# A change to a kernel

A Trainium2 kernel in Tile for eight cores. Each change is traced through the code before it is run; then its result is given, and at the end why.

## The inputs

From the reference program:

~~~python
D_MODEL = 2048
BATCH = 1
SEQ = 512
DEPTH = 1
CHUNK = 64
Q_BLOCK = 128
HEAD_DIM = 64
N_HEADS_DIFF = D_MODEL // (4 * HEAD_DIM)
N_HEADS_SB = D_MODEL // (4 * HEAD_DIM)
N_HEADS_CH = D_MODEL // (4 * HEAD_DIM)
DIFF_WIDTH = N_HEADS_DIFF * 2 * HEAD_DIM
SB_WIDTH = N_HEADS_SB * HEAD_DIM
CH_WIDTH = N_HEADS_CH * HEAD_DIM
MIX_WIDTH = DIFF_WIDTH + SB_WIDTH + CH_WIDTH
QKV_WIDTH = 3 * MIX_WIDTH
LEFT_CHUNKS = 8
BAND = (LEFT_CHUNKS + 1) * CHUNK
MAX_REL = 128
N_REL = (CHUNK - 1) + MAX_REL + 1
D_FF = 5632
CONV_WIDTH = 3
NORM_EPS = 1e-6
SUBLN_EPS = 1e-5
kernel_name = 'hybrid_chunk_causal_diff_sb_band_encoder'
_drawn_inputs = setup_float32
def setup_float32(seed: int = 0) -> dict:
    key = jax.random.key(0)
    ks = jax.random.split(key, 20)
    def nrm(k, shape, scale):
        return jax.random.normal(k, shape, jnp.float32) * scale
    def gain(k, shape):
        return 1.0 + nrm(k, shape, 0.05)
    return {
        'x': nrm(ks[0], (BATCH, SEQ, D_MODEL), 1.0),
        'attn_norm': gain(ks[1], (DEPTH, D_MODEL)),
        'w_qkv': nrm(ks[2], (DEPTH, D_MODEL, QKV_WIDTH), D_MODEL ** -0.5),
        'lambda_q1': nrm(ks[3], (DEPTH, HEAD_DIM), 0.1),
        'lambda_k1': nrm(ks[4], (DEPTH, HEAD_DIM), 0.1),
        'lambda_q2': nrm(ks[5], (DEPTH, HEAD_DIM), 0.1),
        'lambda_k2': nrm(ks[6], (DEPTH, HEAD_DIM), 0.1),
        'diff_subln': gain(ks[7], (DEPTH, 2 * HEAD_DIM)),
        'sb_norm': gain(ks[8], (DEPTH, N_HEADS_SB, HEAD_DIM)),
        'rel_bias': nrm(ks[9], (DEPTH, N_HEADS_CH, N_REL), 0.2),
        'ch_norm': gain(ks[10], (DEPTH, N_HEADS_CH, HEAD_DIM)),
        'w_o': nrm(ks[11], (DEPTH, MIX_WIDTH, D_MODEL), MIX_WIDTH ** -0.5),
        'ffn_norm': gain(ks[12], (DEPTH, D_MODEL)),
        'w_gate': nrm(ks[13], (DEPTH, D_MODEL, D_FF), D_MODEL ** -0.5),
        'w_up': nrm(ks[14], (DEPTH, D_MODEL, D_FF), D_MODEL ** -0.5),
        'conv_w': nrm(ks[15], (DEPTH, CONV_WIDTH, D_FF), CONV_WIDTH ** -0.5),
        'conv_b': nrm(ks[16], (DEPTH, D_FF), 0.02),
        'w_down': nrm(ks[17], (DEPTH, D_FF, D_MODEL), D_FF ** -0.5),
        'final_norm': gain(ks[18], (D_MODEL,)),
    }
def setup_float32(seed=0):
    import zlib
    import numpy as np
    out = dict(_drawn_inputs(seed))
    spreads = {}
    factors = {'lambda_q1': 4.379,
     'lambda_k1': 3.175,
     'lambda_q2': 64.0,
     'sb_norm': 2.939,
     'ch_norm': 2.73,
     'conv_b': 6.856,
     'diff_subln': 4.242,
     'ffn_norm': 3.115}
    for name, (base, spread) in spreads.items():
        noise = np.random.default_rng([zlib.crc32(name.encode()), seed]).standard_normal(out[name].shape)
        drawn = base * np.exp(spread * noise) if base else spread * noise
        out[name] = jnp.asarray(drawn.astype(out[name].dtype))
    for name, factor in factors.items():
        out[name] = (out[name] * factor).astype(out[name].dtype)
    return out
def setup_inputs():
    return {k: jnp.asarray(v).astype(jnp.bfloat16) for k, v in setup_float32(0).items()}
~~~

## The kernel

This version passes the check below. Parts that the changes do not touch are left out, as marked.

~~~python
import numpy as np
import concourse.bass as bass
from concourse import mybir
BF = mybir.dt.bfloat16
F32 = mybir.dt.float32
ACT = mybir.ActivationFunctionType
ALU = mybir.AluOpType
AX = mybir.AxisListType
GROUPS = [list(range(8))]
CORES = ("core_a", "core_b", "hbm")
NEG = -30000.0
def input_shard_spec():
    return {
        "w_o": (None, None, CORES),
        "w_gate": (None, None, CORES),
        "w_up": (None, None, CORES),
        "w_down": (None, None, CORES),
        "conv_w": (None, None, CORES),
        "conv_b": (None, CORES),
        "sb_norm": (None, CORES, None),
        "ch_norm": (None, CORES, None),
        "rel_bias": (None, CORES, None),
# ... lines 23 to 25 left out
def _alibi_table():
    p = np.arange(128)[:, None]
    j = np.arange(512)[None, :]
    dist = np.abs(p - j + 384).astype(np.float32)
    tab = np.stack([-(2.0 ** (-(h + 1))) * dist for h in range(8)]).astype(np.float32)
    mask = (j - 384) // 64 > p // 64
    tab = np.where(mask[None], np.float32(NEG), tab)
    return tab.reshape(8 * 128, 512)
class Timeline:
    def __init__(self):
        self.busy = []
    def reserve(self, at, dur):
        pos = 0
        for n, (b, e) in enumerate(self.busy):
            if at + dur <= b:
                pos = n
                break
            at = max(at, e)
        else:
            pos = len(self.busy)
        self.busy.insert(pos, (at, at + dur))
        return at + dur
def interleave(chains, banks, hop=0.2):
    now, free, events = 0.0, banks, {}
    engines = {e: Timeline() for e in "VAP"}
    live = [[g, 0.0, next(g)] for g in chains]
    while live:
        moved = True
        while moved:
            moved = False
            for c in list(live):
                while c[2] is not None and c[2][0] != "burst":
                    kind, arg = c[2][0], c[2][1]
                    if kind == "wait":
                        if arg not in events:
                            break
                        c[1] = max(c[1], events[arg])
                    elif kind == "take":
                        spare = c[2][3] if len(c[2]) > 2 and c[2][2] not in events else 0
                        if free < arg + spare or c[1] > now:
                            break
                        free -= arg
                        c[1] = now
                    elif kind == "give":
                        free += arg
                    elif kind == "set":
                        events[arg] = c[1] + (c[2][2] if len(c[2]) > 2 else 0.0)
                    elif kind == "ops":
                        last = None
                        for e, d in arg:
                            c[1] = engines[e].reserve(c[1] + (hop if e != last else 0.0), d)
                            last = e
                        c[1] += hop
                    c[2] = next(c[0], None)
                    moved = True
                if c[2] is None:
                    live.remove(c)
        if not live:
            break
        ready = [c for c in live if c[2][0] == "burst"]
        c = next((c for c in ready if c[1] <= now), None)
        if c is None:
            later = [c[1] for c in live if c[2][0] == "burst" or c[2][0] == "take" and c[1] > now]
            assert later, [c[2] for c in live]
            now = min(later)
            continue
        now = max(now, c[1]) + c[2][1]
        c[1] = now
        c[2] = next(c[0], None)
        if c[2] is None:
            live.remove(c)
def kernel(tc, ins, outs):
    nc = tc.nc
    PE, DVE, SC, PL, SP = nc.tensor, nc.vector, nc.scalar, nc.gpsimd, nc.sync
    pid = SP.partition_id()
    pid_g = PL.partition_id()
    out = outs[0][0]
    x = ins["x"][0]
    alibi_dram = nc.inline_tensor(_alibi_table(), name="alibi_table")
    relrow_dram = nc.dram_tensor("relrow_scratch", [1, 640], BF)
    SC.preload_act_table_set("natural_log_exp_and_others")
    P = tc.sbuf_pool(name="persist", bufs=1)
    pp = P.__enter__()
    psA_cm = tc.psum_pool(name="ps", bufs=1)
    ps = psA_cm.__enter__()
    def bank(shape, dt=F32, name="pb"):
        return ps.tile(shape, dt, tag="bank", bufs=8, name=name)
    wo = pp.tile([128, 16, 256], BF, name="wo")
    wgu = pp.tile([128, 16, 1408], BF, name="wgu")
    wd = pp.tile([128, 8, 5, 256], BF, name="wd")
    wd6 = pp.tile([128, 4, 256], BF, name="wd6")
    ygd = [pp.tile([128, 8, 256], BF, name=f"ygd{h}") for h in range(2)]
    ygs = [pp.tile([128, 8, 256], BF, name=f"ygs{h}") for h in range(2)]
    xg = [[pp.tile([128, 8, 256 + 4 * m], BF, name=f"xg{h}_{m}") for m in range(2)] for h in range(2)]
    x1T = pp.tile([128, 2, 512], BF, name="x1T")
    xsend = [[pp.tile([128, 256 + 4 * m], BF, name=f"xsend{h}_{m}") for m in range(2)] for h in range(2)]
    ph1_cm = tc.sbuf_pool(name="ph1", bufs=1)
    p1 = ph1_cm.__enter__()
    w1 = p1.tile([128, 16, 2, 3, 64], BF, name="w1")
    w2 = p1.tile([128, 16, 3, 128], BF, name="w2")
    wd_flat = wd[:].rearrange("p r t d -> p (r t d)")
    x0 = p1.tile([128, 2, 2048], BF, name="x0")
    xs = [x0[:], wd_flat[:, 0:4096].rearrange("p (b d) -> p b d", b=2)]
    hT = [p1.tile([128, 16, 256], BF, name=f"hT{h}") for h in range(2)]
    xcol = p1.tile([128, 4, 256], BF, name="xcol")
    ones_b = pp.tile([128, 128], BF, name="ones_b")
    DVE.memset(ones_b[:], 1.0)
    ones_f = pp.tile([128, 128], F32, name="ones_f")
    DVE.memset(ones_f[:], 1.0)
    ident_f = pp.tile([128, 128], F32, name="ident_f")
    PL.affine_select(out=ident_f[:], in_=ones_f[:], pattern=[[-1, 128]], compare_op=ALU.is_equal, fill=0.0, base=0, channel_multiplier=1)
    ident = pp.tile([128, 128], BF, name="ident")
    DVE.tensor_copy(ident[:], ident_f[:])
    anti = pp.tile([128, 128], BF, name="anti")
    PL.affine_select(out=anti[:], in_=ones_f[:], pattern=[[1, 128]], compare_op=ALU.is_equal, fill=0.0, base=-127, channel_multiplier=1)
    anti96 = pp.tile([96, 96], BF, name="anti96")
    PL.affine_select(out=anti96[:], in_=ones_f[0:96, 0:96], pattern=[[1, 96]], compare_op=ALU.is_equal, fill=0.0, base=-95, channel_multiplier=1)
    nones = pp.tile([128, 128], BF, name="nones")
    DVE.memset(nones[:], -1.0)
    negU = pp.tile([128, 128], BF, name="negU")
    PL.affine_select(out=negU[:], in_=nones[:], pattern=[[-1, 128]], compare_op=ALU.is_ge, fill=0.0, base=0, channel_multiplier=1)
    ones_d = pp.tile([128, 128], BF, name="ones_d")
    DVE.memset(ones_d[:], 1.0 / 128)
    ones_s = pp.tile([128, 128], BF, name="ones_s")
# ... lines 150 to 152 left out
    onec = pp.tile([128, 1], BF, name="onec")
    DVE.memset(onec[:], 1.0)
    nhalf = pp.tile([128, 2], F32, name="nhalf")
    DVE.memset(nhalf[:], -0.5)
    eps6 = pp.tile([128, 1], F32, name="eps6")
    DVE.memset(eps6[:], 1e-6)
    eps5 = pp.tile([128, 1], F32, name="eps5")
    DVE.memset(eps5[:], 1e-5)
    def load_x(h, c):
        SP.dma_start(
            out=xs[h][:, :, c * 512:(c + 1) * 512],
            in_=x[h * 256:(h + 1) * 256, c * 512:(c + 1) * 512].rearrange("(b p) d -> p b d", p=128),
        )
    wq = ins["w_qkv"][0]
    wq1 = wq[:, 3072:6144].rearrange("(k p) (s c) -> p k s c", p=128, c=512)
    wq2 = wq[:, 0:3072].rearrange("(k p) (s c) -> p k s c", p=128, c=1024)
    def load_w1(c):
        for k in range(4 * c, 4 * c + 4):
            SP.dma_start(out=w1[:, k].rearrange("p t s c -> p (t s) c"), in_=wq1[:, k, :, bass.ds(pid * 64, 64)])
    def load_w2(c):
        for k in range(4 * c, 4 * c + 4):
            SP.dma_start(out=w2[:, k], in_=wq2[:, k, :, bass.ds(pid * 128, 128)])
    grow = pp.tile([16, 128], BF, name="grow")
    SC.dma_start(out=grow[:], in_=ins["attn_norm"][0].rearrange("(k p) -> k p", p=128))
    relb = pp.tile([2, 96], BF, name="relb")
    SC.dma_start(out=relb[:], in_=ins["rel_bias"][0, 0].rearrange("(a p) -> a p", p=96))
    for c in range(4):
        load_x(0, c)
        load_x(1, c)
    for c in range(4):
        load_w1(c)
    for c in range(4):
        load_w2(c)
    alibi = pp.tile([128, 512], BF, name="alibi")
    PL.dma_start(out=alibi[:], in_=alibi_dram[bass.ds(pid_g * 128, 128), :])
    prow = pp.tile([31, 128], BF, name="prow")
    DVE.memset(prow[:], 0.0)
    PL.dma_start(out=prow[2:3, :], in_=ins["diff_subln"][0:1, :])
    PL.dma_start(out=prow[3:4, 0:64], in_=ins["sb_norm"][0, 0:1, :])
    PL.dma_start(out=prow[3:4, 64:128], in_=ins["ch_norm"][0, 0:1, :])
    lamv = pp.tile([128, 4, 64], BF, name="lamv")
    for i, n in enumerate(("lambda_q1", "lambda_k1", "lambda_q2", "lambda_k2")):
        PL.dma_start(out=lamv[:, i, :], in_=ins[n][0:1, :].broadcast_to([128, 64]))
    PL.dma_start(out=prow[4:6, :], in_=ins["ffn_norm"][0].rearrange("(a p) -> a p", p=128))
    for j in range(4):
        cv = ins["conv_w"][0, j, :] if j < 3 else ins["conv_b"][0, :]
        PL.dma_start(out=prow[6 + 5 * j:11 + 5 * j, :], in_=cv[0:640].rearrange("(t p) -> t p", p=128))
    PL.dma_start(out=prow[26:29, 0:64], in_=ins["conv_w"][0, :, 640:704])
    PL.dma_start(out=prow[29:30, 0:64], in_=ins["conv_b"][0:1, 640:704])
    gfin = pp.tile([128, 256], BF, name="gfin")
    PL.dma_start(out=gfin[:], in_=ins["final_norm"].rearrange("(o d) -> o d", o=1).broadcast_to([128, 256]))
    gcol_p = bank([128, 16], BF, name="gcol_p")
    PE.transpose(gcol_p[:], grow[:], ident[0:16, 0:16])
    gcol_f = pp.tile([128, 16], F32, name="gcol_f")
    DVE.tensor_copy(gcol_f[:], gcol_p[:])
    def cw(j, t, m):
        c = 6 + 5 * j + t if t < 5 else 26 + j
        return prm[0:m, c:c + 1]
    prm = pp.tile([128, 32], F32, name="prm")
    neglam = pp.tile([128, 1], F32, name="neglam")
    gy_f = pp.tile([128, 2], F32, name="gy_f")
    gffn_f = prm[:, 4:6]
    def lambda_column():
        lam2 = pp.tile([128, 2, 64], F32, name="lam2")
        DVE.tensor_tensor(lam2[:], lamv[:, 0:4:2, :], lamv[:, 1:4:2, :], ALU.mult)
        lams = pp.tile([128, 2], F32, name="lams")
        DVE.tensor_reduce(lams[:], lam2[:], AX.X, ALU.add)
        lame = pp.tile([128, 2], F32, name="lame")
        SC.activation(lame[:], lams[:], ACT.Exp)
        DVE.tensor_tensor(neglam[:], lame[:, 1:2], lame[:, 0:1], ALU.subtract)
        DVE.tensor_scalar(neglam[:], neglam[:], -0.2, None, ALU.add)
    def parameters(after, after2):
        prm_p = bank([128, 32], BF, name="prm_p")
        tp_ = PE.transpose(prm_p[:, 0:31], prow[:], ident[0:31, 0:31])
        tc.add_manual_dep(tp_.ins, after.ins.name, mybir.DependencyInfo(mybir.DependencyClass.NoSync, mybir.DependencyReason.DATA), reason="order")
        DVE.tensor_copy(prm[:, 0:31], prm_p[:, 0:31])
        DVE.tensor_scalar(gy_f[:, 0:1], prm[:, 2:3], 0.8, None, ALU.mult)
        DVE.tensor_copy(gy_f[:, 1:2], prm[:, 3:4])
    qbc = p1.tile([128, 2, 512], BF, name="qbc")
    qa = p1.tile([128, 2, 512], BF, name="qa")
# ... lines 233 to 235 left out
    kbc = p1.tile([128, 512], BF, name="kbc")
    ka = p1.tile([128, 512], BF, name="ka")
    vbc = p1.tile([128, 4, 2, 64], BF, name="vbc")
    va = p1.tile([128, 4, 128], BF, name="va")
    rb2 = [pp.tile([128, 256], F32, name=f"rb{h}") for h in range(2)]
    rst = [p1.tile([128, 2], F32, name=f"rst{h}") for h in range(2)]
    def broadcast_rows(pool, r, dst):
        rh = pool.tile([128, 2], BF, name="rh", tag="rh", bufs=2)
        DVE.tensor_copy(rh[:], r[:])
        parts = pool.tile([128, 2, 2], F32, name="rpt", tag="rpt", bufs=2)
        DVE.tensor_copy(parts[:, 0, :], rh[:])
        DVE.tensor_tensor(parts[:, 1, :], r[:], rh[:], ALU.subtract)
        dg = pool.tile([128, 2, 2, 128], BF, name="dgr", tag="dgr", bufs=1)
        for l in range(2):
            for b in range(2):
                DVE.tensor_scalar(dg[:, l, b, :], ident[:], parts[:, l, b:b + 1], None, ALU.mult)
        def finish():
            rp = bank([128, 256], name="rp")
            for l in range(2):
                PE.matmul(rp[:], ones_b[:], dg[:, l].rearrange("p b c -> p (b c)"), start=l == 0, stop=l == 1)
            DVE.tensor_copy(dst[:], rp[:])
        return finish
    def rms_x(h):
        ssq = p1.tile([128, 2], F32, name=f"ssq{h}")
        for b in range(2):
            SC.activation(wd_flat[:, 4096 + b * 2048:6144 + b * 2048], xs[h][:, b, :], ACT.Square, accum_out=ssq[:, b:b + 1])
        lg = p1.tile([128, 2], F32, name=f"lg{h}")
        SC.activation(lg[:], ssq[:], ACT.Ln, scale=1.0 / 2048, bias=eps6[:])
        SC.activation(rst[h][:], lg[:], ACT.Exp, scale=-0.5)
    def transpose_chunk(h, c):
        tp = bank([128, 4, 256], BF, name="tp")
        for j in range(4):
            for b in range(2):
                PE.transpose(tp[:, j, b * 128:(b + 1) * 128], xs[h][:, b, (4 * c + j) * 128:(4 * c + j + 1) * 128], ident[:])
        if h and c:
            for j in range(4):
                SC.activation(hT[h][:, 4 * c + j, :], tp[:, j, :], ACT.Copy, scale=gcol_f[:, 4 * c + j:4 * c + j + 1])
        else:
            DVE.tensor_tensor(hT[h][:, 4 * c:4 * c + 4, :], tp[:], gcol_f[:, 4 * c:4 * c + 4].unsqueeze(2).broadcast_to([128, 4, 256]), ALU.mult)
    def qk_steps(h, g, ks, qk):
        for k in ks:
            if g == 1:
                lq, lk = (w1[:, k, t, 0:2].rearrange("p s c -> p (s c)") for t in range(2))
            else:
                lq, lk = w2[:, k, 0, :], w2[:, k, 1, :]
            st, sp = k == 0, k == 15
            PE.matmul(qk[:, 0, :], lq, hT[h][:, k, :], start=st, stop=sp, skip_group_check=True)
            last = PE.matmul(qk[:, 1, :], lk, hT[h][:, k, :], start=False, stop=sp, skip_group_check=True)
        return last
    def v_steps(h, g, ks, vv):
        for k in ks:
            rv = w1[:, k, :, 2, :] if g == 1 else w2[:, k, 2, :]
            for b in range(2):
                PE.matmul(vv[:, 2 * h + b, :], hT[h][:, k, b * 128:(b + 1) * 128], rv, start=k == 0 and b == 0 and h == 0, stop=k == 15, skip_group_check=True)
    def qkv_evac(h, g, qk, vv):
        q, kk, v = (qbc, kbc, vbc) if g == 1 else (qa, ka, va)
        cs = slice(h * 256, h * 256 + 256)
        lo, hi = slice(0, 64), slice(64, 128)
        DVE.scalar_tensor_tensor(q[lo, 0, cs], qk[lo, 0, :], 0.125, rb2[h][lo], ALU.mult, ALU.mult)
        if g == 1:
            DVE.tensor_tensor(kk[lo, cs], qk[hi, 0, :], rb2[h][hi], ALU.mult)
            DVE.scalar_tensor_tensor(q[hi, 1, cs], qk[lo, 1, :], 0.125, rb2[h][lo], ALU.mult, ALU.mult)
            d = DVE.tensor_tensor(kk[hi, cs], qk[hi, 1, :], rb2[h][hi], ALU.mult)
        else:
            DVE.scalar_tensor_tensor(q[hi, 1, cs], qk[hi, 0, :], 0.125, rb2[h][hi], ALU.mult, ALU.mult)
            d = DVE.tensor_tensor(kk[:, cs], qk[:, 1, :], rb2[h][:], ALU.mult)
        for b in range(2):
            o = v[:, 2 * h + b]
            if g == 1:
                o = o.rearrange("p s c -> p (s c)")
            SC.activation(o, vv[:, 2 * h + b, :], ACT.Copy, scale=rst[h][:, b:b + 1])
        return d
    def qkv_tiles():
        return bank([128, 2, 256], name="qk")
    def v_tile():
        return bank([128, 4, 128], name="vv")
    def band_table():
        relc = pp.tile([96, 2], BF, name="relc")
        relc_p = bank([96, 2], BF, name="relc_p")
        PE.transpose(relc_p[:], relb[:], ident[0:2, 0:2])
        DVE.tensor_copy(relc[:], relc_p[:])
        return lambda: band_finish(relc)
    def band_finish(relc):
        relp = bank([1, 192], name="relp")
        PE.matmul(relp[:, 0:96], relc[:, 1:2], anti96[:], start=True, stop=True)
        PE.matmul(relp[:, 96:192], relc[:, 0:1], anti96[:], start=False, stop=True, skip_group_check=True)
        relrow = pp.tile([1, 640], BF, name="relrow")
        DVE.memset(relrow[:], 1.0)
        DVE.tensor_copy(relrow[:, 383:575], relp[:])
        DVE.tensor_scalar(relrow[:, 0:383], relrow[:, 0:383], relrow[:, 383:384], None, ALU.mult)
        DVE.tensor_scalar(relrow[:, 575:640], relrow[:, 575:640], relrow[:, 574:575], None, ALU.mult)
        PL.dma_start(out=relrow_dram[:, :], in_=relrow[:])
        band = pp.tile([128, 512], BF, name="band")
        src = relrow_dram[0:1, 0:512]
        PL.dma_start(out=band[:], in_=bass.AP(src.tensor, src.offset, [[1, 128], [1, 512]]))
        PL.memset(band[64:128, 448:512], NEG)
        return band
    def pv(oT, rows, cols, lhs, rhs, first):
        PE.matmul(oT[rows, 0, cols], lhs, rhs, start=first, stop=True, skip_group_check=True)
    def stick_breaking(h, oT):
# ... lines 336 to 339 left out
        def diag_off(kb):
            return where[kb][1] + (128 if kb == 2 * h + 1 and where[kb][2] == 256 else 0)
        def mask(t, kb):
            d = t[:, diag_off(kb):diag_off(kb) + 128]
            PL.affine_select(out=d, in_=d, pattern=[[1, 128]], compare_op=ALU.is_gt, fill=0.0, base=0, channel_multiplier=-1)
        def scores():
            for ti, bl in enumerate(tiles):
                W = sum(w for _, w in bl)
# ... lines 348 to 354 left out
            for ti, bl in enumerate(tiles):
                W = sum(w for _, w in bl)
                e = p1.tile([128, 512], F32, name="sbe", tag="sbe", bufs=3)
# ... lines 358 to 365 left out
        def suffix():
# ... lines 367 to 372 left out
            for ti, bl in enumerate(tiles):
                W = sum(w for _, w in bl)
# ... lines 375 to 379 left out
        def values():
            for n, (kb, w) in enumerate(blocks):
                ti, off, _ = where[kb]
                pv(oT, slice(0, 64), slice(256 - w, 256), vbc[:, kb, 0, :], aas[ti][:, off:off + w], n == 0)
        return scores, suffix, values
    def softmax_block(i, maps, table, flipm, kk, name):
        W = (i + 1) * 128
        nm = len(maps)
        negm = p1.tile([128, 2], F32, name=name + "m", tag=name + "m", bufs=2)
        ls = p1.tile([128, 2], F32, name=name + "l", tag=name + "l", bufs=2)
        e = p1.tile([128, nm, 512], BF, name=name + "e", tag=name + "e", bufs=2)
# ... lines 391 to 397 left out
        dg = p1.tile([128, 2, 128], BF, name=name + "d", tag=name + "d", bufs=2)
        pts = p1.tile([128, 512], BF, name=name + "p", tag=name + "p", bufs=2)
        def scores():
# ... lines 401 to 411 left out
            rl = p1.tile([128, 2], F32, name=name + "r", tag=name + "r", bufs=2)
# ... lines 413 to 417 left out
        def normalise():
            first = True
            for kb in range(i + 1):
                for m in range(nm):
                    PE.matmul(pt[:, kb * 128:(kb + 1) * 128], e[:, m, kb * 128:(kb + 1) * 128], dg[:, m, :], start=first, stop=True, skip_group_check=True)
                    first = False
            if nm == 2:
                DVE.tensor_copy(pts[:, :W], pt)
            else:
                SC.activation(pts[:, :W], pt, ACT.Copy)
        return scores, normalise, pts
    def attention_block(i, oT, started, diff):
        if diff:
            scores, normalise, pts = softmax_block(i, [qa[:, 0, :], qa[:, 1, :]], alibi, ident, ka, "a")
        else:
            scores, normalise, pts = softmax_block(i, [qbc[:, 1, :]], band, anti, kbc, "c")
        def values():
            cols = slice((i % 2) * 128, (i % 2) * 128 + 128)
            for kb in range(i + 1):
                w = pts[:, kb * 128:(kb + 1) * 128]
                if diff:
                    pv(oT, slice(0, 128), cols, va[:, kb, :], w, not started)
                else:
                    pv(oT, slice(64, 128), cols, vbc[:, kb, 1, :], w, not started)
                started.append(1)
        return scores, normalise, values
    def head_norm(oT, ones, eps, g, ysend):
        sq = p1.tile([128, 256], BF, name="sq", tag="sq", bufs=2)
        SC.activation(sq[:], oT[:, 0, :], ACT.Square)
        def finish():
            ss = oT[:, 1, :]
            PE.matmul(ss, ones[:], sq[:], start=False, stop=True, skip_group_check=True)
            r = p1.tile([128, 256], F32, name="rr", tag="rr", bufs=1)
            SC.activation(r[:], ss, ACT.Ln, bias=eps[:])
            SC.activation(r[:], r[:], ACT.Exp, scale=-0.5)
            DVE.scalar_tensor_tensor(ysend[:], oT[:, 0, :], g, r[:], ALU.mult, ALU.mult)
        return finish
    korder = list(range(0, 16, 2)) + list(range(1, 16, 2))
    vshared = {}
    def ffn_steps(h, t, gu, ns):
        first = None
        for n in ns:
            k = korder[n]
            xk = xg[h][k % 2][:, k // 2, 0:256]
            if t < 5:
                for i in range(2):
                    d = PE.matmul(gu[:, i, :], wgu[:, k, i * 768 + t * 128:i * 768 + (t + 1) * 128], xk, start=n == 0 and i == 0, stop=n == 15, skip_group_check=True)
            else:
                d = PE.matmul(gu[:, 0, :], wgu[:, k, 640:768], xk, start=n == 0, stop=n == 15)
            first = first or d
        return first
    def ffn_matmul(h, t):
        gu = bank([128, 2, 256], name="gu")
        first = ffn_steps(h, t, gu, range(16))
        tc.add_manual_dep(first.ins, vshared["last"].ins.name, mybir.DependencyInfo(mybir.DependencyClass.NoSync, mybir.DependencyReason.DATA), reason="order")
        return gu
    def rms_x1(h, pool):
        st = pool.tile([128, 2], F32, name="st", tag="st", bufs=2)
        DVE.tensor_reduce(st[:], xg[h][1][:, :, 256:260].rearrange("p r (l b) -> p b r l", b=2), AX.XY, ALU.add)
        DVE.tensor_scalar(st[:], st[:], 1.0 / 2048, 1e-6, ALU.mult, ALU.add)
        PL.tensor_tensor(st[:], st[:], nhalf[:], ALU.pow)
        return broadcast_rows(pool, st, rb2[h])
    ys_d = [p1.tile([128, 256], BF, name=f"ysd{h}") for h in range(2)]
    ys_s = [p1.tile([128, 256], BF, name=f"yss{h}") for h in range(2)]
    with tc.collective(replica_groups=GROUPS, shared_outs=[t[:] for t in ygd + ygs + xg[0] + xg[1]], sems=8) as cc:
        def send(dst, src, sem):
            inc = cc.remote_dma_broadcast_einops(dst[:], src[:], remote_sem=sem, repeat="R p f -> S p R f")
            cc.wait_inc(sem, inc, acquire=[dst[:]])
        class OutProj:
            def __init__(self, h):
                self.h = h
                self.sq = p1.tile([128, 2, 256], BF, name="sqx", tag="sqx", bufs=1)
                self.xo = [bank([128, 2, 256], name="xo") for _ in range(2)]
            def residual(self, m):
                for b in range(2):
                    PE.matmul(self.xo[m][:, 0, b * 128:(b + 1) * 128], xcol[:, 2 * self.h + b, m * 128:(m + 1) * 128], ident[:], start=b == 0, stop=False, skip_group_check=True)
            def heads(self, m, diff, rs):
                src, base = (ygd, 0) if diff else (ygs, 8)
                for r in rs:
                    PE.matmul(self.xo[m][:, 0, :], wo[:, base + r, m * 128:(m + 1) * 128], src[self.h][:, r, :], start=False, stop=diff and r == 7, skip_group_check=True)
            def done(self, m):
                h, xo = self.h, self.xo[m][:, 0, :]
                DVE.tensor_scalar(xsend[h][m][:, 0:256], xo, gffn_f[:, m:m + 1], None, ALU.mult)
                if m == 0:
                    send(xg[h][0], xsend[h][0], cc.sems[4 + 2 * h])
                SC.activation(self.sq[:, m, :], xo, ACT.Square)
                SC.activation(x1T[:, m, h * 256:h * 256 + 256], xo, ACT.Copy)
            def sumsq(self):
                h = self.h
                s1 = self.xo[0][:, 1, 0:2]
                for m in range(2):
                    for b in range(2):
                        self.last = PE.matmul(s1[:, b:b + 1], self.sq[:, m, b * 128:(b + 1) * 128], onec[:], start=False, stop=m == 1, skip_group_check=True)
                DVE.tensor_copy(xsend[h][1][:, 256:258], s1)
                DVE.tensor_tensor(xsend[h][1][:, 258:260], s1, xsend[h][1][:, 256:258], ALU.subtract)
                send(xg[h][1], xsend[h][1], cc.sems[5 + 2 * h])
        qk1, qk3, vv1 = qkv_tiles(), qkv_tiles(), v_tile()
        with tc.manual_schedule(engines={mybir.EngineType.PE, mybir.EngineType.DVE, mybir.EngineType.Activation}):
            transpose_chunk(0, 0)
            transpose_chunk(1, 0)
            for c in range(1, 4):
                transpose_chunk(0, c)
                transpose_chunk(1, c)
            band_rows = band_table()
            rms_x(0)
            rows = broadcast_rows(p1, rst[0], rb2[0])
            rms_x(1)
            for h, c in ((0, 0), (1, 0), (0, 1), (1, 1), (0, 2), (0, 3)):
                if (h, c) == (0, 1):
                    band = band_rows()
                if (h, c) == (0, 3):
                    rows()
                ks = range(4 * c, 4 * c + 4)
                last = qk_steps(h, 1, ks, (qk1, qk3)[h])
                v_steps(h, 1, ks, vv1)
            qkv_evac(0, 1, qk1, vv1)
        paced = []
        def pace(d, n=5):
            if len(paced) >= n:
                tc.add_manual_dep(d.ins, paced[-n].ins.name, mybir.DependencyInfo(mybir.DependencyClass.Sync, mybir.DependencyReason.DATA), reason="pace")
            paced.append(d)
        SP.dma_start(out=xcol[:], in_=x[:, bass.ds(pid * 256, 256)].rearrange("(b p) d -> p b d", p=128))
        wo_d = ins["w_o"][0]
        SP.dma_start(out=wo[:, 0:8, :], in_=wo_d[0:1024, :].rearrange("(r p) d -> p r d", p=128))
        SP.dma_start(out=wo[0:64, 8:16, :], in_=wo_d[1024:1536, :].rearrange("(r p) d -> p r d", p=64))
        SP.dma_start(out=wo[64:128, 8:16, :], in_=wo_d[1536:2048, :].rearrange("(r p) d -> p r d", p=64))
        for c in range(8):
            rows, ks = slice(c * 256, (c + 1) * 256), slice(2 * c, 2 * c + 2)
            pace(SP.dma_start(out=wgu[:, ks, 0:704], in_=ins["w_gate"][0, rows, :].rearrange("(k p) f -> p k f", p=128)))
            pace(SP.dma_start(out=wgu[:, ks, 768:1408], in_=ins["w_up"][0, rows, 0:640].rearrange("(k p) f -> p k f", p=128)))
            pace(SP.dma_start(out=wgu[:, ks, 704:768], in_=ins["w_up"][0, rows, 640:704].rearrange("(k p) f -> p k f", p=128)))
        wdd = ins["w_down"][0].rearrange("(r f) d -> r f d", r=8)
        for r in range(8):
            pace(SP.dma_start(out=wd[:, r], in_=wdd[r, 0:640, :].rearrange("(t p) d -> p t d", p=128)), 2)
        for o in range(2):
            pace(SP.dma_start(out=wd6[o * 64:o * 64 + 64], in_=wdd[o:8:2, 640:704, :].rearrange("r p d -> p r d")), 2)
        oTs, oTd, gus = {}, {}, {}
        starts = {("s", 0): [], ("s", 1): [], ("d", 0): [], ("d", 1): []}
        def sb_chain(h):
            nz = h + 1
            yield "wait", f"q{h}"
            if h:
                yield "wait", "sb0"
            yield "take", nz + 1, "oTd0", 2 * h
            oTs[h] = bank([128, 2, 256], name="oTs")
            scores, suffix, values = stick_breaking(h, oTs[h])
            yield "set", f"oTs{h}"
            yield "burst", 0.2 * nz
            scores()
            for d in (0.0, 0.12)[:nz][::-1]:
                yield "ops", [("V", 0.47 + d), ("A", 0.82 + 2 * d), ("V", 0.47 + d)]
            yield "ops", [("P", 0.5)]
            yield "burst", 0.4 * nz
            suffix()
            yield "ops", [("A", 0.4 * nz), ("P", 0.5)]
            yield "burst", 0.3 * nz
            values()
            yield "give", nz
            yield "set", f"sb{h}"
        def softmax_chain(i, diff):
            h = i // 2
            nb = 2 if diff and i >= 2 else 1
            yield "wait", f"qa{h}" if diff else f"oTs{h}"
            if not diff and i >= 2:
                yield "wait", f"c{i - 2}"
            if diff and i % 2:
                yield "wait", f"oTd{h}"
            yield "take", nb + (diff and i % 2 == 0), "oTd0", 0 if h == 0 else 2
            if diff and i % 2 == 0:
                oTd[h] = bank([128, 2, 256], name="oTd")
                yield "set", f"oTd{h}"
            oT = oTd[h] if diff else oTs[h]
            scores, normalise, values = attention_block(i, oT, starts["d" if diff else "s", h], diff)
            yield "burst", (0.14 * (i + 1)) * (1 + diff)
            scores()
            red, ex = 0.07 + 0.13 * (i + 1), 0.23 + 0.105 * (i + 1)
            if diff:
                yield "ops", [("V", 2 * red), ("A", 2 * ex), ("V", 0.5)]
            else:
                yield "ops", [("V", red), ("A", ex), ("V", 0.25)]
            yield "burst", 0.066 * (i + 1) * (1 + diff)
            normalise()
            yield "ops", [("V" if diff else "A", red)]
            yield "burst", 0.066 * (i + 1)
            values()
            yield "give", nb
            yield "set", f"{'d' if diff else 'c'}{i}"
        def norm_chain(h, diff):
            for e in ([f"d{2 * h}", f"d{2 * h + 1}"] if diff else [f"sb{h}", f"c{2 * h}", f"c{2 * h + 1}"]):
                yield "wait", e
            if diff:
                f = head_norm(oTd[h], ones_d, eps5, gy_f[:, 0:1], ys_d[h])
            else:
                f = head_norm(oTs[h], ones_s, eps6, gy_f[:, 1:2], ys_s[h])
            yield "ops", [("A", 0.26)]
            yield "burst", 0.14
            f()
            yield "ops", [("A", 0.7), ("V", 0.4)]
            if diff:
                send(ygd[h], ys_d[h], cc.sems[2 * h + 1])
            else:
                send(ygs[h], ys_s[h], cc.sems[2 * h])
            yield "set", f"yg{'d' if diff else 's'}{h}", 3.4
            yield "give", 1
        def qkv_chain(h):
            if h == 0:
                vshared[0] = v_tile()
            else:
                yield "wait", "qkv0"
                yield "take", 1
            qk, vv = qkv_tiles(), vshared[0]
            for k in range(16):
                yield "burst", 0.4
                qk_steps(h, 2, [k], qk)
                v_steps(h, 2, [k], vv)
            qkv_evac(h, 2, qk, vv)
            if h == 0:
                lambda_column()
            yield "set", f"qkv{h}"
            yield "ops", [("A", 0.5), ("V", 1.1)]
            yield "set", f"qa{h}"
            yield "give", 1 + h
        def out_chain(h):
            if h:
                yield "wait", "x1T0"
            yield "wait", f"ygs{h}"
            yield "take", 2
            o = OutProj(h)
            for m in range(2):
                yield "burst", 0.14
                o.residual(m)
                for j in range(2):
                    yield "burst", 0.53
                    o.heads(m, False, range(4 * j, 4 * j + 4))
            yield "wait", f"ygd{h}"
            for m in range(2):
                for j in range(2):
                    yield "burst", 0.53
                    o.heads(m, True, range(4 * j, 4 * j + 4))
                o.done(m)
                if m == 0:
                    yield "set", f"x{h}_0", 4.0
            yield "set", f"x1T{h}"
            yield "ops", [("A", 0.52)]
            yield "burst", 0.06
            o.sumsq()
            vshared["last"] = o.last
            yield "ops", [("V", 0.6)]
            yield "set", f"x{h}_1", 3.4
            yield "give", 2
        def ffn_chain(t):
            yield "wait", "x0_0"
            yield "take", 1
            gus[t] = bank([128, 2, 256], name="gu")
            for n in range(16):
                if n == 8:
                    yield "wait", "x0_1"
                yield "burst", 0.27
                ffn_steps(0, t, gus[t], [n])
        def rms_chain():
            yield "wait", "x0_1"
            yield "take", 1
            f = rms_x1(0, p1)
            yield "ops", [("V", 0.2), ("P", 0.66), ("V", 0.9)]
            yield "burst", 0.27
            f()
            yield "give", 1
        def first_chain():
            yield "ops", [("V", 1.4)]
            yield "set", "q0"
            rows = broadcast_rows(p1, rst[1], rb2[1])
            yield "ops", [("V", 0.9)]
            yield "burst", 0.27
            rows()
            for k in range(8, 16):
                yield "burst", 0.4
                d = qk_steps(1, 1, [k], qk3)
                v_steps(1, 1, [k], vv1)
            parameters(d, qkv_evac(1, 1, qk3, vv1))
            yield "ops", [("V", 1.4)]
            yield "set", "q1"
            yield "give", 2
        chains = [rms_chain(), norm_chain(0, False), norm_chain(0, True),
                  sb_chain(0), softmax_chain(0, False), softmax_chain(1, False),
                  softmax_chain(0, True), softmax_chain(1, True),
                  norm_chain(1, False), norm_chain(1, True), sb_chain(1), softmax_chain(2, False), softmax_chain(3, False),
                  first_chain(), qkv_chain(0), out_chain(0), softmax_chain(2, True), softmax_chain(3, True), qkv_chain(1),
                  out_chain(1), ffn_chain(0), ffn_chain(1), ffn_chain(2), ffn_chain(3)]
        with tc.manual_schedule(engines={mybir.EngineType.PE}):
            interleave(chains, 4)
    ph1_cm.__exit__(None, None, None)
    ph2_cm = tc.sbuf_pool(name="ph2", bufs=1, reuse_waits="tile")
    p2 = ph2_cm.__enter__()
    actg = [[p2.tile([128, 8, 256], BF, name=f"ag{h}_{t}") for t in range(6)] for h in range(2)]
    og = [p2.tile([128, 8, 258], BF, name=f"og{i}") for i in range(4)]
    with tc.collective(replica_groups=GROUPS, shared_outs=[t[:] for a in actg for t in a[:5]] + [a[5][0:64] for a in actg] + [t[:] for t in og], sems=16) as cc:
        def send2(dst, src, sem):
            inc = cc.remote_dma_broadcast_einops(dst[:], src[:], remote_sem=sem, repeat="R p f -> S p R f")
            cc.wait_inc(sem, inc, acquire=[dst[:]])
        halo = [p2.tile([128, 2], BF, name=f"halo{t}") for t in range(6)]
        def ffn_act(h, t, gu):
            m = 128 if t < 5 else 64
            g = p2.tile([128, 2, 258], BF, name="gs", tag="gs", bufs=3)
# ... lines 721 to 731 left out
            c = p2.tile([128, 256], BF, name="cs", tag="cs", bufs=3)
# ... lines 733 to 735 left out
            s = p2.tile([128, 256], BF, name="ss", tag="ss", bufs=3)
            SC.activation(s[0:m], c[0:m], ACT.Silu, bias=cw(3, t, m))
            a = p2.tile([128, 256], BF, name="as", tag="as", bufs=6)
# ... lines 739 to 742 left out
        def down_tile(i):
# ... lines 744 to 755 left out
            os_ = p2.tile([128, 258], BF, name="os", tag="os", bufs=2)
            jk = p2.tile([128, 256], BF, name="jk", tag="jk", bufs=2)
            sf = p2.tile([128, 1], F32, name="sf", tag="sf", bufs=2)
# ... lines 759 to 763 left out
        def final_tile(i):
            st = p2.tile([128, 1], F32, name="fst", tag="fst", bufs=2)
# ... lines 766 to 768 left out
            o = p2.tile([128, 8, 256], BF, name="fo", tag="fo", bufs=2)
# ... lines 770 to 795 left out
~~~

## The check

Each version is built for the chip and then run in the instruction-level simulator with its race detector on. The run must end, and the outputs must be finite and agree with the reference within bounds. A version can fail by a data race, a semaphore race, a deadlock, NaN or inf, wrong values, a read of memory that it has not written, or a refusal by the build. The simulator fills memory that was never written with NaN and refuses most reads of bytes that still belong to an earlier tile. Tile gives a tile its slot at its first write; tiles of one tag take their slots in the order in which the code first writes them, while other ready work may be reordered; a deadlock over slots is found when the kernel is built.

## Change 1, to the kernel above

~~~diff
--- before.py
+++ after.py
@@ -45,10 +45,10 @@
             pos = len(self.busy)
         self.busy.insert(pos, (at, at + dur))
         return at + dur
-def interleave(chains, banks, hop=0.2):
-    now, free, events = 0.0, banks, {}
+def interleave(chains, banks, start, hop=0.2):
+    now, free, events = start, banks, {}
     engines = {e: Timeline() for e in "VAP"}
-    live = [[g, 0.0, next(g)] for g in chains]
+    live = [[g, start, next(g)] for g in chains]
     while live:
         moved = True
         while moved:
@@ -70,6 +70,8 @@
                         free += arg
                     elif kind == "set":
                         events[arg] = c[1] + (c[2][2] if len(c[2]) > 2 else 0.0)
+                    elif kind == "at":
+                        c[1] = max(c[1], arg)
                     elif kind == "ops":
                         last = None
                         for e, d in arg:
@@ -97,8 +99,6 @@
 def kernel(tc, ins, outs):
     nc = tc.nc
     PE, DVE, SC, PL, SP = nc.tensor, nc.vector, nc.scalar, nc.gpsimd, nc.sync
-    pid = SP.partition_id()
-    pid_g = PL.partition_id()
     out = outs[0][0]
     x = ins["x"][0]
     alibi_dram = nc.inline_tensor(_alibi_table(), name="alibi_table")
@@ -158,6 +158,8 @@
     DVE.memset(eps6[:], 1e-6)
     eps5 = pp.tile([128, 1], F32, name="eps5")
     DVE.memset(eps5[:], 1e-5)
+    relrow = pp.tile([1, 640], BF, name="relrow")
+    DVE.memset(relrow[:], 1.0)
     def load_x(h, c):
         SP.dma_start(
             out=xs[h][:, :, c * 512:(c + 1) * 512],
@@ -173,16 +175,21 @@
         for k in range(4 * c, 4 * c + 4):
             SP.dma_start(out=w2[:, k], in_=wq2[:, k, :, bass.ds(pid * 128, 128)])
     grow = pp.tile([16, 128], BF, name="grow")
-    SC.dma_start(out=grow[:], in_=ins["attn_norm"][0].rearrange("(k p) -> k p", p=128))
     relb = pp.tile([2, 96], BF, name="relb")
-    SC.dma_start(out=relb[:], in_=ins["rel_bias"][0, 0].rearrange("(a p) -> a p", p=96))
     for c in range(4):
         load_x(0, c)
-        load_x(1, c)
+    SC.dma_start(out=grow[:], in_=ins["attn_norm"][0].rearrange("(k p) -> k p", p=128))
+    SC.dma_start(out=relb[:], in_=ins["rel_bias"][0, 0].rearrange("(a p) -> a p", p=96))
+    load_x(1, 0)
+    pid = SP.partition_id()
     for c in range(4):
         load_w1(c)
+    load_x(1, 1)
     for c in range(4):
         load_w2(c)
+    load_x(1, 2)
+    load_x(1, 3)
+    pid_g = PL.partition_id()
     alibi = pp.tile([128, 512], BF, name="alibi")
     PL.dma_start(out=alibi[:], in_=alibi_dram[bass.ds(pid_g * 128, 128), :])
     prow = pp.tile([31, 128], BF, name="prow")
@@ -201,10 +208,11 @@
     PL.dma_start(out=prow[29:30, 0:64], in_=ins["conv_b"][0:1, 640:704])
     gfin = pp.tile([128, 256], BF, name="gfin")
     PL.dma_start(out=gfin[:], in_=ins["final_norm"].rearrange("(o d) -> o d", o=1).broadcast_to([128, 256]))
-    gcol_p = bank([128, 16], BF, name="gcol_p")
-    PE.transpose(gcol_p[:], grow[:], ident[0:16, 0:16])
     gcol_f = pp.tile([128, 16], F32, name="gcol_f")
-    DVE.tensor_copy(gcol_f[:], gcol_p[:])
+    def gains():
+        gcol_p = bank([128, 16], BF, name="gcol_p")
+        PE.transpose(gcol_p[:], grow[:], ident[0:16, 0:16])
+        DVE.tensor_copy(gcol_f[:], gcol_p[:])
     def cw(j, t, m):
         c = 6 + 5 * j + t if t < 5 else 26 + j
         return prm[0:m, c:c + 1]
@@ -255,19 +263,27 @@
                 PE.matmul(rp[:], ones_b[:], dg[:, l].rearrange("p b c -> p (b c)"), start=l == 0, stop=l == 1)
             DVE.tensor_copy(dst[:], rp[:])
         return finish
-    def rms_x(h):
-        ssq = p1.tile([128, 2], F32, name=f"ssq{h}")
+    ssq = [p1.tile([128, 2, 4], F32, name=f"ssq{h}") for h in range(2)]
+    def square_x(h, cs, c):
         for b in range(2):
-            SC.activation(wd_flat[:, 4096 + b * 2048:6144 + b * 2048], xs[h][:, b, :], ACT.Square, accum_out=ssq[:, b:b + 1])
+            SC.activation(wd_flat[:, 4096:4096 + 2048][:, cs], xs[h][:, b, cs], ACT.Square, accum_out=ssq[h][:, b, c:c + 1])
+    def rms_x(h, n):
         lg = p1.tile([128, 2], F32, name=f"lg{h}")
-        SC.activation(lg[:], ssq[:], ACT.Ln, scale=1.0 / 2048, bias=eps6[:])
+        if n > 1:
+            DVE.tensor_reduce(lg[:], ssq[h][:, :, 0:n], AX.X, ALU.add)
+            src = lg
+        else:
+            src = ssq[h][:, :, 0]
+        SC.activation(lg[:], src if n == 1 else lg[:], ACT.Ln, scale=1.0 / 2048, bias=eps6[:])
         SC.activation(rst[h][:], lg[:], ACT.Exp, scale=-0.5)
     def transpose_chunk(h, c):
         tp = bank([128, 4, 256], BF, name="tp")
         for j in range(4):
             for b in range(2):
                 PE.transpose(tp[:, j, b * 128:(b + 1) * 128], xs[h][:, b, (4 * c + j) * 128:(4 * c + j + 1) * 128], ident[:])
-        if h and c:
+        return tp
+    def evac_chunk(h, c, tp):
+        if h and c == 2:
             for j in range(4):
                 SC.activation(hT[h][:, 4 * c + j, :], tp[:, j, :], ACT.Copy, scale=gcol_f[:, 4 * c + j:4 * c + j + 1])
         else:
@@ -319,8 +335,6 @@
         relp = bank([1, 192], name="relp")
         PE.matmul(relp[:, 0:96], relc[:, 1:2], anti96[:], start=True, stop=True)
         PE.matmul(relp[:, 96:192], relc[:, 0:1], anti96[:], start=False, stop=True, skip_group_check=True)
-        relrow = pp.tile([1, 640], BF, name="relrow")
-        DVE.memset(relrow[:], 1.0)
         DVE.tensor_copy(relrow[:, 383:575], relp[:])
         DVE.tensor_scalar(relrow[:, 0:383], relrow[:, 0:383], relrow[:, 383:384], None, ALU.mult)
         DVE.tensor_scalar(relrow[:, 575:640], relrow[:, 575:640], relrow[:, 574:575], None, ALU.mult)
@@ -513,23 +527,30 @@
                 send(xg[h][1], xsend[h][1], cc.sems[5 + 2 * h])
         qk1, qk3, vv1 = qkv_tiles(), qkv_tiles(), v_tile()
         with tc.manual_schedule(engines={mybir.EngineType.PE, mybir.EngineType.DVE, mybir.EngineType.Activation}):
-            transpose_chunk(0, 0)
-            transpose_chunk(1, 0)
-            for c in range(1, 4):
-                transpose_chunk(0, c)
-                transpose_chunk(1, c)
+            def qkv1(h, c):
+                ks = range(4 * c, 4 * c + 4)
+                qk_steps(h, 1, ks, (qk1, qk3)[h])
+                v_steps(h, 1, ks, vv1)
+            tps = [transpose_chunk(0, 0)]
+            gains()
+            evac_chunk(0, 0, tps[0])
+            tp = transpose_chunk(0, 1)
             band_rows = band_table()
-            rms_x(0)
+            evac_chunk(0, 1, tp)
+            tps = [transpose_chunk(0, c) for c in (2, 3)]
+            evac_chunk(0, 2, tps[0])
+            band = band_rows()
+            evac_chunk(0, 3, tps[1])
+            square_x(0, slice(0, 2048), 0)
+            rms_x(0, 1)
+            qkv1(0, 0)
+            evac_chunk(1, 0, transpose_chunk(1, 0))
+            qkv1(1, 0)
             rows = broadcast_rows(p1, rst[0], rb2[0])
-            rms_x(1)
-            for h, c in ((0, 0), (1, 0), (0, 1), (1, 1), (0, 2), (0, 3)):
-                if (h, c) == (0, 1):
-                    band = band_rows()
-                if (h, c) == (0, 3):
-                    rows()
-                ks = range(4 * c, 4 * c + 4)
-                last = qk_steps(h, 1, ks, (qk1, qk3)[h])
-                v_steps(h, 1, ks, vv1)
+            qkv1(0, 1)
+            rows()
+            for c in (2, 3):
+                qkv1(0, c)
             qkv_evac(0, 1, qk1, vv1)
         paced = []
         def pace(d, n=5):
@@ -541,11 +562,13 @@
         SP.dma_start(out=wo[:, 0:8, :], in_=wo_d[0:1024, :].rearrange("(r p) d -> p r d", p=128))
         SP.dma_start(out=wo[0:64, 8:16, :], in_=wo_d[1024:1536, :].rearrange("(r p) d -> p r d", p=64))
         SP.dma_start(out=wo[64:128, 8:16, :], in_=wo_d[1536:2048, :].rearrange("(r p) d -> p r d", p=64))
-        for c in range(8):
-            rows, ks = slice(c * 256, (c + 1) * 256), slice(2 * c, 2 * c + 2)
-            pace(SP.dma_start(out=wgu[:, ks, 0:704], in_=ins["w_gate"][0, rows, :].rearrange("(k p) f -> p k f", p=128)))
-            pace(SP.dma_start(out=wgu[:, ks, 768:1408], in_=ins["w_up"][0, rows, 0:640].rearrange("(k p) f -> p k f", p=128)))
-            pace(SP.dma_start(out=wgu[:, ks, 704:768], in_=ins["w_up"][0, rows, 640:704].rearrange("(k p) f -> p k f", p=128)))
+        for lo, hi in ((0, 384), (384, 704)):
+            for c in range(8):
+                rows, ks = slice(c * 256, (c + 1) * 256), slice(2 * c, 2 * c + 2)
+                for name, off, e in (("w_gate", 0, hi), ("w_up", 768, min(hi, 640))):
+                    pace(SP.dma_start(out=wgu[:, ks, off + lo:off + e], in_=ins[name][0, rows, lo:e].rearrange("(k p) f -> p k f", p=128)))
+                if lo:
+                    pace(SP.dma_start(out=wgu[:, ks, 704:768], in_=ins["w_up"][0, rows, 640:704].rearrange("(k p) f -> p k f", p=128)))
         wdd = ins["w_down"][0].rearrange("(r f) d -> r f d", r=8)
         for r in range(8):
             pace(SP.dma_start(out=wd[:, r], in_=wdd[r, 0:640, :].rearrange("(t p) d -> p t d", p=128)), 2)
@@ -627,6 +650,7 @@
                 yield "take", 1
             qk, vv = qkv_tiles(), vshared[0]
             for k in range(16):
+                yield "at", 18.9 + 0.55 * k
                 yield "burst", 0.4
                 qk_steps(h, 2, [k], qk)
                 v_steps(h, 2, [k], vv)
@@ -668,6 +692,7 @@
         def ffn_chain(t):
             yield "wait", "x0_0"
             yield "take", 1
+            yield "at", 46.0 if t < 3 else 57.0
             gus[t] = bank([128, 2, 256], name="gu")
             for n in range(16):
                 if n == 8:
@@ -683,28 +708,46 @@
             f()
             yield "give", 1
         def first_chain():
+            arrive = (0.0, 17.0, 28.0, 29.0)
+            for c in range(4):
+                if c:
+                    yield "at", arrive[c]
+                    yield "take", 1
+                    yield "burst", 0.95
+                    evac_chunk(1, c, transpose_chunk(1, c))
+                    square_x(1, slice(c * 512, (c + 1) * 512), c)
+                    if c == 3:
+                        rms_x(1, 4)
+                        rows = broadcast_rows(p1, rst[1], rb2[1])
+                    yield "ops", [("A", 1.44)] if c == 2 else [("V", 1.14)]
+                    yield "give", 1
+                    for k in range(4 * c, 4 * c + 4):
+                        yield "burst", 0.4
+                        d = qk_steps(1, 1, [k], qk3)
+                        v_steps(1, 1, [k], vv1)
+                else:
+                    square_x(1, slice(0, 512), 0)
+            yield "ops", [("V", 0.6)]
+            yield "take", 1
+            yield "burst", 0.27
+            rows()
+            yield "give", 1
+            parameters(d, qkv_evac(1, 1, qk3, vv1))
+            yield "ops", [("V", 1.8)]
+            yield "set", "q1"
+            yield "give", 2
+        def start_chain():
             yield "ops", [("V", 1.4)]
             yield "set", "q0"
-            rows = broadcast_rows(p1, rst[1], rb2[1])
-            yield "ops", [("V", 0.9)]
-            yield "burst", 0.27
-            rows()
-            for k in range(8, 16):
-                yield "burst", 0.4
-                d = qk_steps(1, 1, [k], qk3)
-                v_steps(1, 1, [k], vv1)
-            parameters(d, qkv_evac(1, 1, qk3, vv1))
-            yield "ops", [("V", 1.4)]
-            yield "set", "q1"
-            yield "give", 2
         chains = [rms_chain(), norm_chain(0, False), norm_chain(0, True),
                   sb_chain(0), softmax_chain(0, False), softmax_chain(1, False),
                   softmax_chain(0, True), softmax_chain(1, True),
+                  start_chain(), qkv_chain(0),
                   norm_chain(1, False), norm_chain(1, True), sb_chain(1), softmax_chain(2, False), softmax_chain(3, False),
-                  first_chain(), qkv_chain(0), out_chain(0), softmax_chain(2, True), softmax_chain(3, True), qkv_chain(1),
+                  first_chain(), out_chain(0), softmax_chain(2, True), softmax_chain(3, True), qkv_chain(1),
                   out_chain(1), ffn_chain(0), ffn_chain(1), ffn_chain(2), ffn_chain(3)]
         with tc.manual_schedule(engines={mybir.EngineType.PE}):
-            interleave(chains, 4)
+            interleave(chains, 4, 16.0)
     ph1_cm.__exit__(None, None, None)
     ph2_cm = tc.sbuf_pool(name="ph2", bufs=1, reuse_waits="tile")
     p2 = ph2_cm.__enter__()
~~~

### Trace

1. The diff, hunk by hunk.
 - `interleave` gains `start` and an `"at"` command. This is Python bookkeeping that fixes the PE order.
 - `pid` and `pid_g` move down, next to their first uses.
 - `relrow` and its memset move up. It is in pool `pp`, [1, 640].
 - The `load_x(1, ...)` DMAs are reordered among the `w1` and `w2` loads, and the `grow` and `relb` DMAs move behind the `load_x(0, c)` loads. The writes go to `grow`, `relb`, `xs[0]`, `xs[1]`, `w1`, `w2`.
 - The `gcol_p` work becomes `gains()`. It uses tag "bank".
 - `rms_x` splits into `square_x` and `rms_x(h, n)`. `ssq` becomes [128, 2, 4], and the junk output is `wd_flat[:, 4096:6144]`.
 - `transpose_chunk` returns `tp`, and `evac_chunk` reads it.
 - The opening manual schedule now covers `xs[0]` chunks 0 to 3 and only chunk 0 of `xs[1]`.
 - The `wgu` loads are cut at column 384.
 - `qkv_chain` and `ffn_chain` get `"at"` times.
 - `first_chain` takes over chunks 1 to 3 of `xs[1]`, its squares and its norm. `start_chain` sets `q0`.

2. Names. `load_w1` closes over `pid`, which is assigned before the first `load_w1(c)`. `pid_g` is assigned just above the `alibi` DMA that uses it. `gcol_f` is created before `gains()`, and `gains()` runs before `evac_chunk(0, 0, tps[0])`. `relrow` is memset ahead of `band_finish`. No name is unbound at its use.

3. `square_x(0, slice(0, 2048), 0)`. The junk slice is 2048 columns, and the input `xs[0][:, b, 0:2048]` is 2048 columns. `accum_out` is `ssq[0][:, b, 0:1]`, one column per `b`. `rms_x(0, 1)` reads `ssq[h][:, :, 0]`, shape [128, 2], matching `lg`. For `h = 1`, columns 0 to 3 are all written (`c = 0` in the `else`, 1 to 3 in the loop) before `tensor_reduce(lg[:], ssq[h][:, :, 0:n], AX.X, ALU.add)`. Shapes and coverage agree.

4. `wgu` cut. The first pass has `lo, hi = 0, 384`: gate 0:384 and up 768:1152. The second has 384, 704: gate 384:704, up 768+384 = 1152 to 768+640 = 1408, and up 640:704 into 704:768. Together 0:1408 is covered once with the same layout.

5. Bank slots in the opening block. First writes run: tp(0,0), `gcol_p`, tp(0,1), `relc_p`, tp(0,2), tp(0,3), `relp`, `qk1`, then `vv1` as the ninth. By `vv1`, DVE has had the `gcol_p` copy and `evac_chunk(0, 0, ...)`, both ahead of it and depending only on earlier PE work. The tenth, tp(1,0), and the eleventh, `qk3`, reuse slots that were evacuated likewise. No cycle appears here.

6. Bank accounting in the chains. `interleave` begins with 4 free. `qk3`, `vv1` and the two tiles of `qkv_chain(0)` make the other 4. `first_chain` takes 1 and gives 1 around each transposed chunk and around `rows()`, and gives 2 at its end. Can its take at 17.0 starve? sb0 takes 2, c0 and c1 one each, which empties the four. All three need only the h = 0 columns and return their transient banks, so the take succeeds later. Whether the late takes (`ffn_chain` holding four from `x0_0`, `out_chain(1)` needing two, d2 needing three) always fit depends on the simulated clock. That would need the whole clock run by hand, and it stays a residual doubt.

7. The bytes behind `xs[1]`. The kernel has `wd_flat = wd[:].rearrange("p r t d -> p (r t d)")` and `xs = [x0[:], wd_flat[:, 0:4096].rearrange(...)]`. The second half of x therefore lives inside the tile `wd`, 10240 columns wide. The final contents of `wd` come from `SP.dma_start(out=wd[:, r], in_=wdd[r, 0:640, :]...)`, r = 0 to 7, each 5 * 256 = 1280 columns: r = 0 writes 0:1280, r = 1 1280:2560, r = 2 2560:3840, r = 3 3840:5120, r = 4 5120:6400.
 Question: does every read of `xs[1]` come before those loads in the traced program?

8. Before the change, `transpose_chunk(1, 0..3)` and `rms_x(1)` all stood in the opening manual schedule, above the `wdd` loop. The loads then followed those reads as writes after reads. After the change only `evac_chunk(1, 0, transpose_chunk(1, 0))` stands there. The `wdd` loop is unchanged context, still above `oTs, oTd, gus = {}, {}, {}`. The remaining reads are in `first_chain`: `evac_chunk(1, c, transpose_chunk(1, c))` and `square_x(1, ...)`. A generator body runs no earlier than `next(g)` inside `interleave(chains, 4, 16.0)`, which is called below the loop.

9. Trips by hand.
 - First: `square_x(1, slice(0, 512), 0)` is emitted at the first `next(g)`. It reads `wd_flat` 0:512 and 2048:2560, after the DMAs of r = 0 and r = 1 have been traced over them.
 - c = 1: transposes read 512:1024 (r = 0) and 2560:3072 (r = 2).
 - c = 3: they read 1536:2048 (r = 1) and 3584:4096 (r = 2 and r = 3).
 
 In the traced order the newest writer of each of these bytes is the `w_down` DMA. Dependencies are taken from access history in that order, so each read is made to wait for that DMA and receives `w_down` rows in place of x. `"at"` only shapes the generator order and does not move the DMA trace.

10. Could this be a race or a hang instead? The reads and the DMAs touch one tile, `wd`, so the dependency is tracked. The `wd` DMAs wait for earlier accessors, namely `load_x`, `transpose_chunk(1, 0)` and the junk squares of h = 0, and for paced earlier DMAs. None waits for anything in `first_chain`, so they land and PE goes on. The bytes are written and belong to the live tile, so a read of foreign or unwritten bytes does not arise. PE is merely held until these loads land.

11. Are the values harmful? `hT[1]` chunks 1 to 3 (contraction steps 4 to 15) become transposed `w_down` times the gain, for all tokens 256 to 511. The squares for all four chunks are of `w_down` too, whose entries are near 5632^-0.5 ≈ 0.013, so `rst[1]` is near 75. That is finite. Chunk 0 of `hT[1]` holds true x, now scaled about 75 times too far. Q, K and V of the second half are therefore wrong in both groups, and so is attention for those tokens.

12. A second effect: the junk of `square_x(1, ...)` goes to columns within 4096:6144 (`[:, cs]`, so all of it over c = 0 to 3) after the r = 3 and r = 4 loads were traced. Parts of `wd[:, 3]` and `wd[:, 4]` then hold squares when the down projection uses them. Its lines are left out, but `wd` has no later load in the printed code, so the loss stands. This also spoils tokens 0 to 255.

13. Weighing. Steps 9 and 12 follow from trace order on every schedule, and Tile synchronises the wrong order cleanly. The doubt of step 6 would stop the build earlier, but nothing printed establishes it. The forecast is a run that ends with finite outputs far from the reference.

Verdict before the run: it gives wrong values (chance of passing: 3 in 100).

### Result

The version read memory that it had not written, or went out of bounds.

~~~text
concourse.bass_interp.WorkerFailure: Worker process crashed during simulation: 1 (exit code 1), 2 (exit code 1), 3 (exit code 1), 4 (exit code 1), 5 (exit code 1), 6 (exit code 1), 7 (exit code 1), 8 (exit code 1)
Worker 1 raised RuntimeError: Attempt to read data for sbuf tensor gy_f_231 (id: 53) accessed memory that's uninitialized
(The other workers' errors are in this exception's `raised`, and on stderr.)
~~~

## Trying a fix

The message says `gy_f` was read uninitialized. Only `parameters` writes it, from `prm`. The change leaves that call at the end of `first_chain`, now behind chunks held to 17.0, 28.0 and 29.0, while `start_chain` sets `q0` alone. By the printed clock, `norm_chain(0, False)` gets `sb0`, `c0` and `c1` near 25.3, so its `head_norm` reads `gy_f[:, 1:2]` before any traced write. A repair must write the parameters before their readers in the trace; the opening block does this without touching the clock or bank counts. Steps 7 to 9 and 12 also hold: `xs[1]` and the junk squares lie in `wd`, whose loads are traced first. These loads must follow the last `square_x(1, ...)`. The `hT[1]` and `rb2[1]` writes still precede `qkv_chain(1)`'s reads by this clock.

~~~diff
--- before.py
+++ after.py
@@ -530,6 +530,7 @@
             def qkv1(h, c):
                 ks = range(4 * c, 4 * c + 4)
-                qk_steps(h, 1, ks, (qk1, qk3)[h])
+                d = qk_steps(h, 1, ks, (qk1, qk3)[h])
                 v_steps(h, 1, ks, vv1)
+                return d
             tps = [transpose_chunk(0, 0)]
             gains()
@@ -551,6 +552,6 @@
             rows()
             for c in (2, 3):
-                qkv1(0, c)
-            qkv_evac(0, 1, qk1, vv1)
+                last = qkv1(0, c)
+            parameters(last, qkv_evac(0, 1, qk1, vv1))
         paced = []
         def pace(d, n=5):
@@ -571,8 +572,9 @@
                     pace(SP.dma_start(out=wgu[:, ks, 704:768], in_=ins["w_up"][0, rows, 640:704].rearrange("(k p) f -> p k f", p=128)))
         wdd = ins["w_down"][0].rearrange("(r f) d -> r f d", r=8)
-        for r in range(8):
-            pace(SP.dma_start(out=wd[:, r], in_=wdd[r, 0:640, :].rearrange("(t p) d -> p t d", p=128)), 2)
-        for o in range(2):
-            pace(SP.dma_start(out=wd6[o * 64:o * 64 + 64], in_=wdd[o:8:2, 640:704, :].rearrange("r p d -> p r d")), 2)
+        def load_wd():
+            for r in range(8):
+                pace(SP.dma_start(out=wd[:, r], in_=wdd[r, 0:640, :].rearrange("(t p) d -> p t d", p=128)), 2)
+            for o in range(2):
+                pace(SP.dma_start(out=wd6[o * 64:o * 64 + 64], in_=wdd[o:8:2, 640:704, :].rearrange("r p d -> p r d")), 2)
         oTs, oTd, gus = {}, {}, {}
         starts = {("s", 0): [], ("s", 1): [], ("d", 0): [], ("d", 1): []}
@@ -718,4 +720,5 @@
                     square_x(1, slice(c * 512, (c + 1) * 512), c)
                     if c == 3:
+                        load_wd()
                         rms_x(1, 4)
                         rows = broadcast_rows(p1, rst[1], rb2[1])
@@ -733,5 +736,5 @@
             rows()
             yield "give", 1
-            parameters(d, qkv_evac(1, 1, qk3, vv1))
+            qkv_evac(1, 1, qk3, vv1)
             yield "ops", [("V", 1.8)]
             yield "set", "q1"
~~~

Every reader of `gy_f` and `prm` now follows their writes, and all reads of `xs[1]` precede the `w_down` loads, which wait for them. No yield changes, so the interleaving that already built remains. The new `prm_p` use needs one transient bank after `qk1` is evacuated, with `qk3` and `vv1` still live; its copy waits only for the `prow` loads. The remaining risks are a scheduling restriction on DMAs traced within the chains and a hidden fault in lines left out. Chance of passing: 84 in 100.

The patched version passed the check.

The run confirms that the earlier `parameters` call and the later `w_down` loads together give outputs within bounds; neither was tried alone, and the patched version was not run on a chip. The patch cures the fault. It gives up some freedom: PE now needs the `prow` loads before any chain. `qkv_chain(1)` still waits only for `qkv0`, so just the planner's clock traces its reads of `hT[1]` and `rb2[1]` after their writes; an event there would secure them.

## Why change 1 failed

The rule comes from dependencies following the traced accesses: a read traced before any writer gets no dependency on a later write. In the passing kernel no event ordered these lines either. `first_chain` had no `"at"`, so the modelled clock alone traced `parameters` earlier, at about 6.6 against 7.7 for `sb0` without contention. A chip would multiply by stale SBUF bytes: harm.

The trace in hindsight. Step 2 stopped short. "No name is unbound at its use." is true of Python names, but the step never asked whether the writes of `gy_f` and `prm` are still traced before their readers, although step 1 noted that `first_chain` had grown. It was assumed that `parameters`, whose call line barely moved, kept its place. Comparing `arrive = (0.0, 17.0, 28.0, 29.0)` with the waits `sb0`, `c0`, `c1` would have shown the reader coming first.

Step 6 left the clock as a residual doubt about banks only. It also wrongly put the take at 17.0 behind those of `sb0`, `c0` and `c1`: none of these can take before `q0` at 17.8, so `first_chain` finds all four banks free. Step 13 then ranked the `wd` fault first; the uninitialised read stops the run before any output comparison.

The `wd` fault of steps 7 to 12 stands by the code, but its effect was never run to an output. The patched version does not have it, because `load_wd()` is traced after the last read of `xs[1]` and the last junk write.

To carry over. When a chain whose tail writes shared parameters is delayed in a planner that decides trace order, find every reader of those tiles and check that the write is still traced first. An event or a fixed place in the program secures that order; where only the modelled clock gives it, the order is sound as long as it holds, and has to be worked out again when a time or a chain changes. A read traced before its writer gets no wait for it, and a read traced after a later overwrite of its bytes gets the later data.
